# A change to a kernel

A Trainium2 kernel in raw Bass. Each change is traced through the code before it is run; then its result is given, and at the end why.

## The inputs

From the reference program:

~~~python
D_MODEL = 1024
BATCH = 1
SEQ = 512
DEPTH = 1
HEAD_DIM = 64
N_HEADS = 8
N_KV_HEADS = 2
GROUP = N_HEADS // N_KV_HEADS
WINDOW = 128
BLOCK = 128
ATTN_SCALE = HEAD_DIM ** -0.5
ATTN_WIDTH = N_HEADS * HEAD_DIM
KV_WIDTH = N_KV_HEADS * HEAD_DIM
CONV_GROUPS = 8
CONV_WIDTH = CONV_GROUPS * 64
CONV_K = 3
IN_WIDTH = ATTN_WIDTH + 2 * KV_WIDTH + 3 * CONV_WIDTH + 2 * D_MODEL
D_FF = 2816
FFN_CONV_K = 3
NORM_EPS = 1e-5
DEPTH_2 = 2
CHUNK = 64
MIX_WIDTH = D_MODEL
ATT_HEADS = 8
ATT_HEAD_DIM = 64
ATT_WIDTH = ATT_HEADS * ATT_HEAD_DIM
LEFT_CHUNKS = 8
BAND = (LEFT_CHUNKS + 1) * CHUNK
REL_CLIP = 256
RET_HEADS = 4
RET_HEAD_DIM = 128
RET_WIDTH = RET_HEADS * RET_HEAD_DIM
SPLIT_WIDTHS = (ATT_WIDTH, ATT_WIDTH, ATT_WIDTH, ATT_WIDTH,
                RET_WIDTH, RET_WIDTH, RET_WIDTH, RET_WIDTH)
IN_WIDTH_2 = sum(SPLIT_WIDTHS)
EPS = 1e-6
ROPE_BASE = 10000.0
NEG_INF = -1e30
_drawn_inputs = setup_inputs
def setup_inputs(seed=0):
    out = dict(first_inputs(seed))
    for name, value in second_inputs(seed + 1).items():
        if name != "x":
            out[name + "_2"] = value
    return out
def setup_inputs(seed=0):
    import zlib
    import numpy as np
    out = dict(_drawn_inputs(seed))
    spreads = {}
    factors = {'sinks': 7.599, 'ffn_norm': 2.922, 'rel_bias_2': 8.0, 'final_gain_2': 2.867}
    for name, (base, spread) in spreads.items():
        noise = np.random.default_rng([zlib.crc32(name.encode()), seed]).standard_normal(out[name].shape)
        drawn = base * np.exp(spread * noise) if base else spread * noise
        out[name] = __import__('jax').numpy.asarray(drawn.astype(out[name].dtype))
    for name, factor in factors.items():
        out[name] = (out[name] * factor).astype(out[name].dtype)
    return out
~~~

## The kernel

This version passes the check below. Parts that the changes do not touch are left out, as marked.

~~~python
from contextlib import ExitStack
import numpy as np
import concourse.bass as bass
from concourse import mybir
F32 = mybir.dt.float32
F32R = mybir.dt.float32r
I32 = mybir.dt.int32
ALU = mybir.AluOpType
ACT = mybir.ActivationFunctionType
P = 128
SEQ = 512
NB = SEQ // P
D = 1024
KT = D // P
D_FF = 2816
FT = D_FF // P
BAND = 639
MASKED = -1e30
NO_MAX = -3e38
EPS1, EPS2 = 1e-5, 1e-6
RET_HEADS, RET_DIM = 4, 128
IN1, BRANCH, OUT1, UP, DOWN = 0, 34, 42, 50, 94
IN2, OUT2, LAYER_UNITS = 116, 148, 40
# ... lines 24 to 38 left out
        decay = np.exp(np.abs(c - p) * log_g) * RET_DIM ** -0.5
# ... lines 40 to 45 left out
def two_pi_parts(scale):
    rest, parts = 2 * np.pi * scale, []
    for _ in range(5):
        unit = 2.0 ** (np.floor(np.log2(rest)) - 8)
        part = np.floor(rest / unit) * unit
        parts.append(float(part))
        rest -= part
    return parts
# ... lines 54 to 57 left out
):
    constants = nc.inline_tensor(shape_constants(), name="shape_constants")
    constants = constants if isinstance(constants, bass.AP) else constants.ap()
    band_rows = nc.dram_tensor("band_rows", (16, BAND + 1), F32, kind="Internal").ap()
    base = (nc.sbuf_base + 63) // 64 * 64
    K = 1024
    placed = [base]
    def keep(name, shape, dt):
        size = int(np.prod(shape[1:])) * 4
        t = nc.alloc_sbuf_tensor_at(name, shape, dt, offset=placed[0])
        placed[0] += (size + 31) // 32 * 32
        return t
    raw = keep("raw", [P, 2, 8, 256], F32)
    w_hi = keep("w_hi", [P, 4, 8, P], F32R)
    w_lo = keep("w_lo", [P, 4, 8, P], F32R)
    h = keep("h", [P, KT, SEQ], F32)
# ... lines 74 to 81 stand in the diff
    cols = keep("cols", [P, N_COLS], F32)
    taps = keep("taps", [P, 132], F32)
    gg = keep("gg", [P, KT], F32)
    sink_cols = keep("sink_cols", [P, 8], F32)
    consts = keep("consts", [P, 2], F32)
    peak = keep("peak", [P, 2, 2], F32)
    neg_peak = keep("neg_peak", [P, 2, 2], F32)
# ... lines 89 to 95 stand in the diff
        end = region + int(kb * K) + size
        assert end <= 229344, (name, end - 229344)
        return nc.alloc_sbuf_tensor_at(name, shape, dt, offset=region + int(kb * K))
# ... lines 99 to 101 left out
    bias_rows = at("bias_rows", [16, 513], F32, 18)
# ... lines 103 to 131 left out
    v2 = at("v2", [P, NB, SEQ], F32, 20)
    rq = at("rq", [P, 4, SEQ], F32, 28)
    rk = at("rk", [P, 4, SEQ], F32, 36)
# ... lines 135 to 154 stand in the diff
    aux = [nc.alloc_psum_tensor(f"aux{i}", [P, SEQ], F32) for i in range(4)]
    def sem(name):
        return nc.alloc_semaphore(name)
# ... lines 158 to 163 stand in the diff
    out_stored = sem("out_stored")
    hi_ready = sem("hi_ready")
    lo_ready = sem("lo_ready")
    unit_done = sem("unit_done")
# ... lines 168 to 176 left out
    sq_ready = sem("sq_ready")
# ... lines 178 to 184 stand in the diff
    conv_made = sem("conv_made")
# ... lines 186 to 207 left out
    g_ready = sem("g_ready")
# ... lines 209 to 214 left out
    ret_read = sem("ret_read")
# ... lines 216 to 222 stand in the diff
    angle_ready = sem("angle_ready")
    rotary_ready = sem("rotary_ready")
# ... lines 225 to 229 left out
    vector_step = sem("vector_step")
# ... lines 231 to 235 left out
        def then(self, instruction):
            self.n += 1
            instruction.then_inc(self.semaphore, 1)
        def settle(self):
            self.engine.wait_ge(self.semaphore, self.n)
# ... lines 241 to 249 left out
    def _(sp):
# ... lines 251 to 270 left out
        for i in range(11):
# ... lines 272 to 277 left out
            sp.wait_ge(lo_ready, 2 * n - 2)
            for j in range(2):
                dst = raw[:, n % 2, 4 * j:4 * j + 4, :].rearrange("p (k c) n -> p k (c n)", c=2)
                src = pair[j].rearrange("p k c n -> p k (c n)")
                sp.dma_start(dst, src).then_inc(raw_loaded[n % 2], 16)
        for layer in range(LAYERS):
# ... lines 284 to 300 stand in the diff
            sp.wait_ge(out_ready, b + 1)
            sp.dma_start(out[0, b * P:(b + 1) * P, :], out_rows[:, b, :]).then_inc(out_stored, 16)
        sp.wait_ge(out_stored, 16 * NB)
    @block.tensor
    def _(pe):
        def products(u, bank, rows, right_hi, right_lo, first, last, waits=None):
            for j, r in enumerate(rows):
# ... lines 308 to 312 left out
                done = pe.matmul(bank, lo, right_hi[j], start=False, stop=last and j == len(rows) - 1)
# ... lines 314 to 318 left out
        def project(u, phase, order=tuple(range(KT)), middle=None, hi=x_hi, lo=x_lo, ready=x_ready,
                    wait=False):
            operands_wait(u)
            bank = main[u % 4][:]
# ... lines 323 to 325 left out
            for part in range(2):
                some = order[4 * part:4 * part + 4]
                done = products(u, bank, some, [hi[:, k, :] for k in some], [lo[:, k, :] for k in some],
                                part == 0, part == 1, lambda j, part=part: tile_wait(4 * part + j))
# ... lines 330 to 338 stand in the diff
            done.then_inc(v_turned, 1)
        def mix(i, step, blocks, value, turned):
# ... lines 341 to 343 left out
            for half in range(2):
                for j, kb in enumerate(blocks):
                    done = pe.matmul(aux[3][:, half * P:(half + 1) * P], value(kb),
# ... lines 347 to 393 left out
        for u in range(IN1, BRANCH):
# ... lines 395 to 399 left out
            project(u, 0, wait=u == 0, middle=(lambda u=u: slot1(first_slot(u))) if attends else None)
# ... lines 401 to 407 stand in the diff
        for u in range(BRANCH, OUT1):
# ... lines 409 to 415 left out
            products(u, aux[u % 4][:], range(4, 8), [conv_hi[:, k, :] for k in range(4)],
                     [conv_lo[:, k, :] for k in range(4)], True, True).then_inc(unit_done, 1)
        for u in range(OUT1, UP):
            project(u, 0, hi=merged_hi, lo=merged_lo, ready=merged_ready, wait=u == OUT1)
# ... lines 420 to 426 stand in the diff
            for j in (2 * panel, 2 * panel + 1):
                half, k = j // 11, 2 * (j % 11)
                if half == 1 and k == 0 and c == 0:
                    pe.wait_ge(bank_empty, emptied(DOWN - 1))
                pe.wait_ge(g_ready, k + 2)
                for ch in range(2):
                    bank = (main if half else aux)[2 * c + ch][:]
                    done = products(u, bank, [4 * (j % 2) + ch, 4 * (j % 2) + 2 + ch],
# ... lines 435 to 441 left out
        for layer in range(LAYERS):
# ... lines 443 to 445 left out
            def ret_mix(r, layer=layer):
                n = 16 * layer + r
                head, j = divmod(r, NB)
                pe.wait_ge(ret_decayed, n + 1)
                if j == 0:
                    if n:
                        pe.wait_ge(ret_read, 4 * layer + head)
                    pe.wait_ge(v_ready, 1 + 8 * layer + 4 + head + 1)
                pe.matmul(aux[2][:, j * P:SEQ], rv[:, j, head * P:(head + 1) * P],
                          decayed[:, r % 2, 0:SEQ - j * P], start=j == 0, stop=j == NB - 1,
                          skip_group_check=True).then_inc(ret_mixed, 1)
            def ret_slot(r, layer=layer):
# ... lines 458 to 468 stand in the diff
                        pe.wait_ge(ret_decayed, n - 1)
                    if j == 0:
                        pe.wait_ge(rotated, 8 * layer + 4 + head + 1)
                    pe.matmul(aux[r % 2][:, 0:SEQ - j * P], rk[:, head, j * P:(j + 1) * P],
                              rq[:, head, j * P:SEQ], start=True, stop=True).then_inc(ret_scored, 1)
            for i in range(32):
                u = u0 + i
                def slot(s, i=i, layer=layer):
# ... lines 477 to 486 left out
                    if 24 <= s < 42:
# ... lines 488 to 505 stand in the diff
                    turn_out = i - 1
# ... lines 507 to 509 left out
                    for b in range(NB):
                        done = pe.transpose(aux[turn_out % 2][:, b * P:(b + 1) * P],
                                            scaled[:, turn_out % 2, b * P:(b + 1) * P], ident[:])
                    done.then_inc(out_turned, 1)
        pe.wait_ge(scaled_ready, KT)
        pe.wait_ge(out_copied, KT - 2)
# ... lines 516 to 526 stand in the diff
        act.dma_start(x_rows[:], x[0].rearrange("(b p) d -> p b d", p=P)).then_inc(x_loaded, 16)
# ... lines 528 to 536 left out
                      conv_w[0].rearrange("j (t p) -> (j t) p", p=P)).then_inc(vec_loaded, 16)
# ... lines 538 to 544 stand in the diff
            if u >= UNITS:
                return
            n = u // 2
            act.wait_ge(raw_loaded[n % 2], 32 * (n // 2 + 1))
            if u >= 4:
                act.wait_ge(unit_done, u - 3)
            act.activation(w_hi[:, u % 4, :, :], raw[:, n % 2, :, (u % 2) * P:(u % 2 + 1) * P],
                           ACT.Copy).then_inc(hi_ready, 1)
        def input_tile(n, k, gain, two=False):
            act.activation(x_hi[:, k, :], h[:, k, :], ACT.Copy, scale=gain).then_inc(x_hi_ready, 1)
            square(n, k, two)
        def square(n, k, two=False):
            if n >= 1:
                act.wait_ge(sq_added, n)
            if two:
# ... lines 560 to 568 stand in the diff
                negative = neg_peak[:, i % 2, half:half + 1]
                if sink is not None:
                    head = sink + half
# ... lines 572 to 589 left out
        for u in range(4):
            split(u)
        act.wait_ge(cols_ready, 1)
# ... lines 593 to 599 stand in the diff
        def attn_round(t):
            act.wait_ge(mixed_read, 4 * t + 4)
            act.activation(attn_hi[:, t, :], q1[:, t, :], ACT.Copy).then_inc(attn_hi_ready, 1)
# ... lines 603 to 641 left out
        for u in range(BRANCH, OUT1):
            m = u - BRANCH
            for g in range(2):
# ... lines 645 to 647 left out
                done = act.activation(gates[:, tile, :], gates[:, tile, :], ACT.Sigmoid,
                                      bias=cols[:, C_BIN + 18 + tile:C_BIN + 19 + tile])
            done.then_inc(gate_ready, 1)
            act.wait_ge(unit_done, u + 1)
            split(u + 4)
            act.wait_ge(merge_made, m + 1)
            act.activation(merged_hi[:, m, :], gates[:, m, :], ACT.Copy).then_inc(merged_hi_ready, 1)
        for u in range(OUT1, UP):
            m = u - OUT1
            act.wait_ge(unit_done, u + 1)
# ... lines 658 to 669 stand in the diff
            act.activation(target, up_in[:, u % 2, 2:SEQ + 2], ACT.Copy,
                           scale=taps[:, 88 + tile:89 + tile]).then_inc(conv_started, 1)
            act.wait_ge(up_made, u - UP + 1)
            if part < 2:
                act.activation(target, target, ACT.Silu).then_inc(silu_ready, 1)
            else:
# ... lines 676 to 684 stand in the diff
                    n = (0 if panel == 5 else 4) + 2 * c + ch
                    k = DOWN_ORDER[n]
                    act.wait_ge(bank_empty, DOWN + n + 1)
                    input_tile(2 * KT + n, k, gg[:, k:k + 1], two=True)
        blocks2 = lambda s: s % NB + 1
        for layer in range(LAYERS):
            u0 = IN2 + LAYER_UNITS * layer
            def slot2(s, layer=layer):
                attention_slot(s, 16 + 16 * layer, blocks2, soft2, turned2, lambda s: None)
            def ret_norm(head, layer=layer):
                act.wait_ge(ret_read, 4 * layer + head + 1)
                act.activation(squares[:, head % 2, :], rq[:, head, :], ACT.Square)\
# ... lines 697 to 725 stand in the diff
                    target = (v2 if i <= 12 else rv)[:, :, t * P:(t + 1) * P]
                    act.activation(target, aux[3][:].rearrange("p (b d) -> p b d", b=NB), ACT.Copy)\
# ... lines 728 to 748 left out
            for i in range(8):
# ... lines 750 to 756 left out
                else:
                    square(n, i)
                    if i >= 1:
                        act.wait_ge(out_turned, i)
                        act.activation(out_rows[:, :, (i - 1) * P:i * P],
                                       aux[(i - 1) % 2][:].rearrange("p (b d) -> p b d", b=NB), ACT.Copy)\
                            .then_inc(out_copied, 1)
# ... lines 764 to 771 stand in the diff
        def split(u):
            if u >= UNITS:
                return
            n = u // 2
            dve.wait_ge(hi_ready, u + 1)
            if u >= 4:
                dve.wait_ge(unit_done, u - 3)
            dve.tensor_tensor(w_lo[:, u % 4, :, :], raw[:, n % 2, :, (u % 2) * P:(u % 2 + 1) * P],
                              w_hi[:, u % 4, :, :].bitcast(F32), ALU.subtract).then_inc(lo_ready, 1)
        def input_rest(n, k, gain):
# ... lines 782 to 794 stand in the diff
            else:
                dve.scalar_tensor_tensor(target, main[u % 4][:], scale, factor[:], ALU.mult, ALU.mult)\
# ... lines 797 to 835 left out
        for k in range(KT):
            dve.wait_ge(x_turned, k + 1)
            dve.tensor_copy(h[:, k, :], main[k % 4][:]).then_inc(h_ready, 1)
            if k < 4:
                split(k)
            if k >= 1:
                dve.wait_ge(h_ready, k)
# ... lines 843 to 853 stand in the diff
                table = window[:, 256 - n * P:256]
                soften(s, n, lambda half: table, 0.125,
                       lambda half: sink_cols[:, 2 * (s // NB) + half:2 * (s // NB) + half + 1], soft1)
# ... lines 857 to 924 left out
        def add_residual(u, k, bank):
            dve.tensor_tensor(h[:, k, :], bank, h[:, k, :], ALU.add).then_inc(bank_empty, 1)
        for u in range(OUT1, UP):
            m = u - OUT1
            dve.wait_ge(unit_done, u + 1)
            split(u + 4)
            add_residual(u, m, main[u % 4][:])
            if m >= 1:
# ... lines 933 to 939 stand in the diff
            split(u + 4)
            if u == UP:
                dve.wait_ge(factor_ready, 2)
                dve.wait_ge(ident_ready, 3)
            tile = 2 * i + part % 2 + (FT if part >= 2 else 0)
            if u >= UP + 2:
                dve.wait_ge(up_made, u - UP - 1)
            apply_factor(u, up_in[:, u % 2, 2:SEQ + 2])
            target = (gate_y if part < 2 else val_y)[:, part % 2, :]
# ... lines 949 to 953 left out
            dve.scalar_tensor_tensor(target, up_in[:, u % 2, 0:SEQ], taps[:, tile:tile + 1], target,
                                     ALU.mult, ALU.add).then_inc(up_made, 1)
            if part >= 2:
                k = 2 * i + part - 2
                dve.wait_ge(up_made, u - UP + 1)
                dve.wait_ge(silu_ready, k + 1)
                dve.tensor_tensor(target, target, gate_y[:, part % 2, :], ALU.mult).then_inc(g_made, 1)
                dve.wait_ge(g_made, k + 1)
# ... lines 962 to 971 stand in the diff
                    add_residual(u, DOWN_ORDER[n], (aux if panel == 5 else main)[2 * c + ch][:])
                for ch in range(2):
                    n = (0 if panel == 5 else 4) + 2 * c + ch
# ... lines 975 to 1008 stand in the diff
                i = 16 + 16 * layer + s
                t, b = divmod(s, NB)
# ... lines 1011 to 1017 left out
            def ret_slot(r, layer=layer):
                n = 16 * layer + r
                if r < 16:
                    head, j = divmod(r, NB)
                    dve.wait_ge(ret_scored, n + 1)
                    if r >= 2:
                        dve.wait_ge(ret_mixed, n - 1)
                    width = SEQ - j * P
                    dve.tensor_tensor(decayed[:, r % 2, 0:width], aux[r % 2][:, 0:width],
                                      decay[:, head, 0:width], ALU.mult).then_inc(ret_decayed, 1)
                if r >= 4 and r % 4 == 0 and r <= 16:
# ... lines 1029 to 1057 stand in the diff
                dve.wait_ge(y_hi_ready, 8 * layer + t + 1)
                dve.tensor_tensor(y_lo[:, t, :], gate2[:, u % 4, :], y_hi[:, t, :].bitcast(F32),
                                  ALU.subtract).then_inc(y_ready, 1)
            for i in range(32):
# ... lines 1062 to 1085 stand in the diff
                    apply_factor(u, k2[:, i - 4, :])
                elif i < 12 or 20 <= i < 24:
# ... lines 1088 to 1120 left out
            for i in range(8):
# ... lines 1122 to 1128 left out
                else:
# ... lines 1130 to 1132 left out
                    dve.tensor_scalar(scaled[:, i % 2, :], h[:, i, :], cols[:, C_FGAIN + i:C_FGAIN + i + 1],
                                      None, ALU.mult).then_inc(scaled_ready, 1)
# ... lines 1135 to 1154 stand in the diff
                           pattern=[[-1, P]], channel_multiplier=1).then_inc(ident_ready, 1)
        steps.then(pool.affine_select(out=window[:], in_=window[:], compare_op=ALU.is_gt, fill=MASKED,
                                      base=0, pattern=[[1, 256]], channel_multiplier=-1))
        steps.settle()
        steps.then(pool.affine_select(out=window[:], in_=window[:], compare_op=ALU.is_ge, fill=MASKED,
                                      base=P, pattern=[[-1, 256]], channel_multiplier=1))
        steps.settle()
        pool.memset(conv_in[:, 0:2], 0.0).then_inc(ident_ready, 1)
        def add_squares(n, which, first):
            target = sum_sq[:, which, :]
# ... lines 1165 to 1167 left out
        def gather(n0, norms_read, two=False):
            for k in range(KT):
                pool.wait_ge(sq_ready, n0 + k + 1)
                if k == 0 and norms_read:
                    pool.wait_ge(norm_summed, norms_read)
                if two:
                    steps.then(add_squares(n0 + k, 1, k == 0))
                if k:
                    pool.wait_ge(sq_added, n0 + k)
                add_squares(n0 + k, 0, k == 0).then_inc(sq_added, 1)
                if two:
                    steps.settle()
# ... lines 1180 to 1185 left out
        for layer in range(LAYERS):
            pool.wait_ge(rel_loaded, 16 * (layer + 1))
            pool.memset(rel[0:64, :, 0:64], MASKED).then_inc(masked, 1)
            for n in range(8 * layer, 8 * layer + 8):
                pool.wait_ge(swap_ready, n + 1)
                if n == 0:
                    pool.wait_ge(rotary_ready, 2)
                steps.then(pool.tensor_tensor(swapped[:], swapped[:], sin_t[:], ALU.mult))
                steps.settle()
# ... lines 1195 to 1201 stand in the diff
        "w_in_2", "w_out_2", "rel_bias_2", "final_gain_2"]
_OUT = ((1, 512, 1024), "float32")
# ... lines 1204 to 1221 left out
~~~

## The check

Each version is built for the chip and then run in the instruction-level simulator with its race detector on. The run must end, and the outputs must be finite and agree with the reference within bounds. A version can fail by a data race, a semaphore race, a deadlock, NaN or inf, wrong values, a read of memory that it has not written, or a refusal by the build. The simulator fills memory that was never written with NaN and refuses most reads of bytes that still belong to an earlier tile.

## Change 1, to the kernel above

~~~diff
--- before.py
+++ after.py
@@ -74,8 +74,9 @@
     x_hi = keep("x_hi", [P, KT, SEQ], F32R)
     x_lo = keep("x_lo", [P, KT, SEQ], F32R)
     factor = keep("factor", [P, SEQ], F32)
-    factor_tmp = keep("factor_tmp", [P, SEQ], F32)
+    diagonal = keep("diagonal", [P, NB, P], F32)
     sum_sq = keep("sum_sq", [P, 2, SEQ], F32)
+    squares_at = placed[0]
     squares = keep("squares", [P, 2, SEQ], F32)
     ident = keep("ident", [P, P], F32)
     mean = keep("mean", [P, P], F32)
@@ -89,7 +90,8 @@
     total = keep("total", [P, 2, 2], F32)
     sink_exp = keep("sink_exp", [P, 2, 2], F32)
     share = keep("share", [P, 2, 2], F32)
-    r_tok = keep("r_tok", [P, NB], F32)
+    r_tok = keep("r_tok", [P, 2, NB], F32)
+    ones = keep("ones", [P, P], F32)
     region = placed[0]
     def at(name, shape, dt, kb):
         size = int(np.prod(shape[1:])) * 4
@@ -135,20 +137,19 @@
     rv = at("rv", [P, NB, SEQ], F32, 44)
     rel = at("rel", [P, 8, SEQ], F32, 52)
     decay = at("decay", [P, RET_HEADS, SEQ], F32, 68)
-    cos_t = at("cos_t", [P, SEQ], F32, 76)
-    sin_t = at("sin_t", [P, SEQ], F32, 78)
+    cos_t = at("cos_t", [P, SEQ], F32, 92)
+    sin_t = at("sin_t", [P, SEQ], F32, 94)
     soft2 = at("soft2", [P, 2, 2, SEQ], F32, 80)
     turned2 = at("turned2", [P, 2, SEQ], F32, 88)
-    straight = at("straight", [P, SEQ], F32, 92)
-    swapped = at("swapped", [P, SEQ], F32, 94)
+    straight = at("straight", [P, SEQ], F32, 76)
+    swapped = at("swapped", [P, SEQ], F32, 78)
     gate2 = at("gate2", [P, 4, SEQ], F32, 80)
     decayed = at("decayed", [P, 2, SEQ], F32, 88)
     y_hi = at("y_hi", [P, KT, SEQ], F32R, 8)
     y_lo = at("y_lo", [P, KT, SEQ], F32R, 52)
-    pos_i = at("pos_i", [P, SEQ], I32, 80)
-    angle = at("angle", [P, SEQ], F32, 82)
-    turns_i = at("turns_i", [P, SEQ], I32, 84)
-    turns_f = at("turns_f", [P, SEQ], F32, 86)
+    angle = at("angle", [P, SEQ], F32, 88)
+    turns_i = nc.alloc_sbuf_tensor_at("turns_i", [P, SEQ], I32, offset=squares_at)
+    turns_f = nc.alloc_sbuf_tensor_at("turns_f", [P, SEQ], F32, offset=squares_at + 4 * SEQ)
     out_rows = at("out_rows", [P, NB, D], F32, 28)
     scaled = at("scaled", [P, 2, SEQ], F32, 44)
     main = [nc.alloc_psum_tensor(f"main{i}", [P, SEQ], F32) for i in range(4)]
@@ -158,6 +159,7 @@
     x_loaded = sem("x_loaded")
     vec_loaded = sem("vec_loaded")
     raw_loaded = [sem("raw_loaded0"), sem("raw_loaded1")]
+    bias_loaded = sem("bias_loaded")
     band_stored = sem("band_stored")
     rel_loaded = sem("rel_loaded")
     const_loaded = sem("const_loaded")
@@ -178,7 +180,12 @@
     sq_added = sem("sq_added")
     norm_summed = sem("norm_summed")
     norm_inverted = sem("norm_inverted")
+    root_ready = sem("root_ready")
+    diagonal_ready = sem("diagonal_ready")
+    factor_spread = sem("factor_spread")
     factor_ready = sem("factor_ready")
+    decay_loaded = sem("decay_loaded")
+    pos_loaded = sem("pos_loaded")
     biased = sem("biased")
     v_turned = sem("v_turned")
     v_ready = sem("v_ready")
@@ -216,7 +223,10 @@
     ret_squared = sem("ret_squared")
     ret_summed = sem("ret_summed")
     ret_inverted = sem("ret_inverted")
-    ret_factor = sem("ret_factor")
+    ret_root_ready = sem("ret_root_ready")
+    ret_diagonal = sem("ret_diagonal")
+    ret_spread = sem("ret_spread")
+    ret_normed = sem("ret_normed")
     y_made = sem("y_made")
     y_hi_ready = sem("y_hi_ready")
     y_ready = sem("y_ready")
@@ -284,17 +294,6 @@
             n0 = (IN2 + LAYER_UNITS * layer) // 2
             for i in range(16):
                 projection(n0 + i, w_in_2[layer], IN2_PANELS[i])
-                if i == 0:
-                    sp.wait_ge(unit_done, IN2 + LAYER_UNITS * layer)
-                    sp.wait_ge(band_stored, 16)
-                    src = bass.AP(band_rows.tensor, 8 * layer * (BAND + 1),
-                                  [[1, P], [BAND + 1, 8], [1, SEQ]])
-                    sp.dma_start(rel[:], src).then_inc(rel_loaded, 16)
-                    if layer == 0:
-                        sp.dma_start(decay[:].rearrange("p h s -> p (h s)"),
-                                     constants[:, 0:RET_HEADS * SEQ]).then_inc(const_loaded, 16)
-                        sp.dma_start(pos_i[:], positions_2.rearrange("(a s) -> a s", a=1)
-                                     .to_broadcast((P, SEQ))).then_inc(const_loaded, 16)
             for i in range(4):
                 projection(n0 + 16 + i, w_out_2[layer], 256 * i)
         for b in range(NB):
@@ -330,9 +329,22 @@
                 if part == 0 and middle:
                     middle()
             done.then_inc(unit_done, 1)
-        def sum_norm(index, which, bank, count):
+        def sum_tokens(column, squared):
+            for b in range(NB):
+                done = pe.matmul(aux[3][:, column + b:column + b + 1], squared[:, b * P:(b + 1) * P],
+                                 mean[:, 0:1], start=True, stop=True)
+            return done
+        def sum_norm(count, norms=1):
             pe.wait_ge(sq_added, count)
-            pe.matmul(bank, mean[:], sum_sq[:, which, :], start=True, stop=True).then_inc(norm_summed, 1)
+            for which in range(norms):
+                done = sum_tokens(NB * which, sum_sq[:, which, :])
+            done.then_inc(norm_summed, 1)
+        def spread_factor(index):
+            pe.wait_ge(diagonal_ready, index + 1)
+            if index == 3:
+                pe.wait_ge(factor_ready, 3)
+            pe.matmul(aux[3][:], ones[:], diagonal[:].rearrange("p b s -> p (b s)"),
+                      start=True, stop=True).then_inc(factor_spread, 1)
         def turn_v(source, index, bank):
             for b in range(NB):
                 done = pe.transpose(bank[:, b * P:(b + 1) * P], source[:, b * P:(b + 1) * P], ident[:])
@@ -401,7 +413,9 @@
             if attends:
                 slot1(first_slot(u) + 1)
             if u == 0:
-                sum_norm(0, 0, aux[3][:], KT)
+                sum_norm(KT)
+            if u == 1:
+                spread_factor(0)
             if u == 6:
                 pe.wait_ge(biased, 6)
                 turn_v(v_raw, 0, aux[3])
@@ -420,7 +434,9 @@
         for u in range(UP, DOWN):
             project(u, 1, wait=u == UP)
             if u == UP:
-                sum_norm(1, 0, aux[3][:], 2 * KT)
+                sum_norm(2 * KT)
+            if u == UP + 1:
+                spread_factor(1)
         for u in range(DOWN, IN2):
             panel, c = divmod(u - DOWN, 2)
             pe.wait_ge(lo_ready, u + 1)
@@ -458,11 +474,16 @@
                 n = 16 * layer + r
                 if 1 <= r <= 16:
                     ret_mix(r - 1)
-                if r >= 6 and (r - 6) % 4 == 0 and r <= 18:
-                    head = (r - 6) // 4
+                if r >= 5 and (r - 5) % 4 == 0:
+                    head = (r - 5) // 4
                     pe.wait_ge(ret_squared, 4 * layer + head + 1)
-                    pe.matmul(aux[3][:], mean[:], squares[:, head % 2, :], start=True, stop=True)\
-                        .then_inc(ret_summed, 1)
+                    if head:
+                        pe.wait_ge(ret_normed, 4 * layer + head)
+                    sum_tokens(0, squares[:, head % 2, :]).then_inc(ret_summed, 1)
+                if r >= 7 and (r - 7) % 4 == 0:
+                    pe.wait_ge(ret_diagonal, 4 * layer + (r - 7) // 4 + 1)
+                    pe.matmul(aux[3][:], ones[:], diagonal[:].rearrange("p b s -> p (b s)"),
+                              start=True, stop=True).then_inc(ret_spread, 1)
                 if r < 16:
                     head, j = divmod(r, NB)
                     if n >= 2:
@@ -488,18 +509,19 @@
                         if s == 26:
                             pe.wait_ge(v_ready, 1 + 8 * layer + 4)
                         slot2(s - 24)
-                    if 44 <= s < 63:
-                        if s == 50:
+                    if 43 <= s < 63:
+                        if s == 49:
                             pe.wait_ge(v_ready, 1 + 8 * layer + 8)
-                        ret_slot(s - 44)
+                        ret_slot(s - 43)
                 order = tuple(DOWN_ORDER) if layer == 0 else tuple(range(KT))
                 project(u, 2 + layer, order=order, wait=i == 0, middle=lambda i=i: slot(2 * i))
                 slot(2 * i + 1)
-                if layer == 0 and i == 1:
-                    sum_norm(2, 0, aux[2][:], 3 * KT)
-                    sum_norm(3, 1, aux[3][:], 3 * KT)
-                if layer == 1 and i == 0:
-                    sum_norm(4, 0, aux[3][:], 4 * KT)
+                if i == 0:
+                    sum_norm((3 + layer) * KT, 2 - layer)
+                if i == 1:
+                    spread_factor(2 + 2 * layer)
+                if i == 2 and layer == 0:
+                    spread_factor(3)
             for i in range(8):
                 project(u0 + 32 + i, layer, hi=y_hi, lo=y_lo, ready=y_ready, wait=i == 0)
                 if layer == LAYERS - 1 and i >= 1:
@@ -516,11 +538,7 @@
         for b in range(NB):
             done = pe.transpose(aux[1][:, b * P:(b + 1) * P], scaled[:, 1, b * P:(b + 1) * P], ident[:])
         done.then_inc(out_turned, 1)
-        pe.wait_ge(sq_added, 5 * KT)
-        for b in range(NB):
-            done = pe.matmul(aux[3][:, b:b + 1], sum_sq[:, 0, b * P:(b + 1) * P], mean[:, 0:1],
-                             start=True, stop=True)
-        done.then_inc(norm_summed, 1)
+        sum_norm(5 * KT)
     @block.scalar
     def _(act):
         steps = Steps(act, scalar_step)
@@ -538,7 +556,7 @@
         act.dma_start(tap_rows[:], ffn_conv_w[0].rearrange("j (t c) -> (j t) c", c=P)
                       .rearrange("(a p) c -> p a c", a=2)).then_inc(vec_loaded, 16)
         act.dma_start(sink_cols[:], sinks.to_broadcast((P, 8))).then_inc(vec_loaded, 16)
-        act.dma_start(bias_rows[:], rel_bias_2.rearrange("l h r -> (l h) r")).then_inc(band_stored, 16)
+        act.dma_start(bias_rows[:], rel_bias_2.rearrange("l h r -> (l h) r")).then_inc(bias_loaded, 16)
         act.dma_start(consts[:], constants[:, RET_HEADS * SEQ:RET_HEADS * SEQ + 2])\
             .then_inc(const_loaded, 16)
         def split(u):
@@ -560,9 +578,12 @@
                 act.activation(squares[:, 1, :], h[:, k, :], ACT.Square,
                                scale=cols[:, C_FIN + k:C_FIN + k + 1])
             act.activation(squares[:, 0, :], h[:, k, :], ACT.Square).then_inc(sq_ready, 1)
-        def norm_factor(index, target):
+        def norm_root(index, norms):
             act.wait_ge(norm_inverted, index + 1)
-            act.activation(target, factor_tmp[:], ACT.Sqrt).then_inc(factor_ready, 1)
+            act.activation(r_tok[:, 0:norms, :], r_tok[:, 0:norms, :], ACT.Sqrt).then_inc(root_ready, 1)
+        def spread(index, target):
+            act.wait_ge(factor_spread, index + 1)
+            act.activation(target[:], aux[3][:], ACT.Copy).then_inc(factor_ready, 1)
         def exps(i, n, soft, sink=None):
             for half in range(2):
                 act.wait_ge(peak_ready, 2 * i + half + 1)
@@ -593,7 +614,8 @@
         for k in range(KT):
             act.wait_ge(h_ready, k + 1)
             input_tile(k, k, cols[:, C_MIX + k:C_MIX + k + 1])
-        norm_factor(0, factor[:])
+        norm_root(0, 1)
+        spread(0, factor)
         blocks1 = lambda s: min(s % NB + 1, 2)
         def slot1(s):
             attention_slot(s, 0, blocks1, soft1, turned1, lambda s: 2 * (s // NB))
@@ -658,12 +680,13 @@
             split(u + 4)
             act.wait_ge(bank_empty, u + 1)
             input_tile(KT + m, m, cols[:, C_FFN + m:C_FFN + m + 1])
+        norm_root(1, 1)
         for u in range(UP, DOWN):
             i, part = divmod(u - UP, 4)
             act.wait_ge(unit_done, u + 1)
             split(u + 4)
             if u == UP:
-                norm_factor(1, factor[:])
+                spread(1, factor)
             tile = 2 * i + part % 2 + (FT if part >= 2 else 0)
             act.wait_ge(bank_empty, u + 1)
             target = (gate_y if part < 2 else val_y)[:, part % 2, :]
@@ -676,9 +699,16 @@
                 k = 2 * i + part - 2
                 act.wait_ge(g_made, k + 1)
                 act.activation(g_hi[:, k, :], target, ACT.Copy).then_inc(g_hi_ready, 1)
+        act.wait_ge(g_ready, FT)
+        act.dma_start(turns_i[:], positions_2.rearrange("(a s) -> a s", a=1).to_broadcast((P, SEQ)))\
+            .then_inc(pos_loaded, 16)
         for u in range(DOWN, IN2):
             act.wait_ge(unit_done, u + 1)
             split(u + 4)
+            if u == DOWN + 7:
+                act.wait_ge(angle_ready, 2)
+                act.activation(sin_t[:], sin_t[:], ACT.Sin).then_inc(rotary_ready, 1)
+                act.activation(cos_t[:], cos_t[:], ACT.Sin).then_inc(rotary_ready, 1)
             panel, c = divmod(u - DOWN, 2)
             if panel in (5, 10):
                 for ch in range(2):
@@ -697,29 +727,36 @@
                     .then_inc(ret_squared, 1)
             def ret_root(head, layer=layer):
                 act.wait_ge(ret_inverted, 4 * layer + head + 1)
-                act.activation(factor_tmp[:], factor_tmp[:], ACT.Sqrt).then_inc(ret_factor, 1)
+                act.activation(r_tok[:, 0, :], r_tok[:, 0, :], ACT.Sqrt).then_inc(ret_root_ready, 1)
             def slot(s, layer=layer):
                 if 24 <= s < 42:
                     slot2(s - 24)
-                r = s - 44
-                if 5 <= r <= 17 and (r - 5) % 4 == 0:
-                    ret_norm((r - 5) // 4)
-                if 7 <= r <= 19 and (r - 7) % 4 == 0:
-                    ret_root((r - 7) // 4)
+                r = s - 43
+                if 4 <= r <= 16 and r % 4 == 0:
+                    ret_norm(r // 4 - 1)
+                if 6 <= r <= 18 and (r - 6) % 4 == 0:
+                    ret_root((r - 6) // 4)
+            act.wait_ge(unit_done, u0)
+            if layer == 0:
+                act.wait_ge(band_stored, 16)
+            src = bass.AP(band_rows.tensor, 8 * layer * (BAND + 1), [[1, P], [BAND + 1, 8], [1, SEQ]])
+            act.dma_start(rel[:], src).then_inc(rel_loaded, 16)
+            if layer == 0:
+                act.dma_start(decay[:].rearrange("p h s -> p (h s)"),
+                              constants[:, 0:RET_HEADS * SEQ]).then_inc(decay_loaded, 16)
             for i in range(32):
                 u = u0 + i
                 slot(2 * i)
-                act.wait_ge(unit_done, u + 1)
-                split(u + 4)
-                if layer == 0 and i == 1:
-                    norm_factor(2, swapped[:])
-                    norm_factor(3, factor[:])
-                    for which in range(2):
-                        act.wait_ge(angle_ready, which + 1)
-                        act.activation((sin_t, cos_t)[which][:], (sin_t, cos_t)[which][:], ACT.Sin)\
-                            .then_inc(rotary_ready, 1)
-                if layer == 1 and i == 0:
-                    norm_factor(4, factor[:])
+                if i != 0:
+                    act.wait_ge(unit_done, u + 1)
+                    split(u + 4)
+                if i == 0:
+                    act.wait_ge(unit_done, u + 1)
+                    split(u + 4)
+                    norm_root(2 + layer, 2 - layer)
+                    spread(2 + 2 * layer, factor)
+                    if layer == 0:
+                        spread(3, swapped)
                 if 9 <= i <= 12 or 21 <= i <= 24:
                     t = i - 9 if i <= 12 else i - 21
                     act.wait_ge(v_turned, 1 + 8 * layer + (t if i <= 12 else 4 + t) + 1)
@@ -764,8 +801,7 @@
         act.wait_ge(out_turned, KT)
         act.activation(out_rows[:, :, (KT - 1) * P:], aux[1][:].rearrange("p (b d) -> p b d", b=NB),
                        ACT.Copy).then_inc(out_copied, 1)
-        act.wait_ge(norm_inverted, 6)
-        act.activation(r_tok[:], r_tok[:], ACT.Sqrt).then_inc(factor_ready, 1)
+        norm_root(4, 1)
     @block.vector
     def _(dve):
         steps = Steps(dve, vector_step)
@@ -782,13 +818,21 @@
             dve.wait_ge(x_hi_ready, n + 1)
             dve.scalar_tensor_tensor(x_lo[:, k, :], h[:, k, :], gain, x_hi[:, k, :].bitcast(F32),
                                      ALU.mult, ALU.subtract).then_inc(x_ready, 1)
-        def invert_norm(index, bank, eps, scale=1.0):
+        def invert_norm(index, eps, two=False):
             dve.wait_ge(norm_summed, index + 1)
-            if index:
-                dve.wait_ge(factor_ready, index)
-            steps.then(dve.tensor_scalar(factor_tmp[:], bank, scale, eps, ALU.mult, ALU.add))
+            steps.then(dve.tensor_scalar(r_tok[:, 0, :], aux[3][:, 0:NB], eps, None, ALU.add))
             steps.settle()
-            dve.reciprocal(factor_tmp[:], factor_tmp[:]).then_inc(norm_inverted, 1)
+            if two:
+                steps.then(dve.scalar_tensor_tensor(r_tok[:, 1, :], r_tok[:, 0, :], EPS2,
+                                                    aux[3][:, NB:2 * NB], ALU.mult, ALU.add))
+                steps.settle()
+            norms = slice(0, 2 if two else 1)
+            dve.reciprocal(r_tok[:, norms, :], r_tok[:, norms, :]).then_inc(norm_inverted, 1)
+        def make_diagonal(which):
+            for b in range(NB):
+                done = dve.tensor_scalar(diagonal[:, b, :], ident[:], r_tok[:, which, b:b + 1], None,
+                                         ALU.mult)
+            done.then_inc(diagonal_ready, 1)
         def apply_factor(u, target, scale=None):
             if scale is None:
                 dve.tensor_tensor(target, main[u % 4][:], factor[:], ALU.mult).then_inc(bank_empty, 1)
@@ -843,11 +887,13 @@
                 input_rest(k - 1, k - 1, cols[:, C_MIX + k - 1:C_MIX + k])
         dve.wait_ge(h_ready, KT)
         input_rest(KT - 1, KT - 1, cols[:, C_MIX + KT - 1:C_MIX + KT])
-        dve.wait_ge(band_stored, 16)
+        dve.wait_ge(bias_loaded, 16)
         dve.tensor_copy(band[:, 0:383], bias_rows[:, 129:512])
         dve.tensor_copy(band[:, 383:BAND], bias_rows[:, 512:513].to_broadcast((16, 256)))
         dve.memset(band[:, BAND:BAND + 1], 0.0).then_inc(band_ready, 1)
-        invert_norm(0, aux[3][:], EPS1)
+        invert_norm(0, EPS1)
+        dve.wait_ge(root_ready, 1)
+        make_diagonal(0)
         def slot1(s):
             if s < 16:
                 n = min(s % NB + 1, 2)
@@ -933,7 +979,9 @@
                 input_rest(KT + m - 1, m - 1, cols[:, C_FFN + m - 1:C_FFN + m])
         dve.wait_ge(bank_empty, UP)
         input_rest(2 * KT - 1, KT - 1, cols[:, C_FFN + KT - 1:C_FFN + KT])
-        invert_norm(1, aux[3][:], EPS1)
+        invert_norm(1, EPS1)
+        dve.wait_ge(root_ready, 2)
+        make_diagonal(0)
         for u in range(UP, DOWN):
             i, part = divmod(u - UP, 4)
             dve.wait_ge(unit_done, u + 1)
@@ -962,10 +1010,45 @@
                 dve.wait_ge(g_hi_ready, k + 1)
                 dve.tensor_tensor(g_lo[:, k, :], target, g_hi[:, k, :].bitcast(F32), ALU.subtract)\
                     .then_inc(g_ready, 1)
+        def take_turns(coarse):
+            steps.settle()
+            steps.then(dve.tensor_scalar(turns_f[:], angle[:], 1.0 / (2 * np.pi * coarse), None, ALU.mult))
+            steps.settle()
+            steps.then(dve.tensor_copy(turns_i[:], turns_f[:]))
+            steps.settle()
+            steps.then(dve.tensor_copy(turns_f[:], turns_i[:]))
+            for part in two_pi_parts(coarse):
+                steps.settle()
+                steps.then(dve.scalar_tensor_tensor(angle[:], turns_f[:], -part, angle[:],
+                                                    ALU.mult, ALU.add))
+        def rotary_step(step):
+            if step == 0:
+                dve.wait_ge(pos_loaded, 16)
+                dve.wait_ge(const_loaded, 16)
+                steps.then(dve.tensor_copy(angle[:], turns_i[:]))
+                steps.settle()
+                steps.then(dve.tensor_scalar(angle[:], angle[:], consts[:, 0:1], None, ALU.mult))
+            elif step < 4:
+                take_turns((2.0 ** 18, 2.0 ** 9, 1.0)[step - 1])
+            else:
+                steps.settle()
+                steps.then(dve.tensor_scalar(angle[:], angle[:], float(np.float32(3.1415925)),
+                                             float(np.float32(-3.1415925)), ALU.min, ALU.max))
+                steps.settle()
+                dve.tensor_scalar(sin_t[:], angle[:], consts[:, 1:2], None, ALU.mult)\
+                    .then_inc(angle_ready, 1)
+                steps.then(dve.tensor_scalar(turns_f[:], angle[:], -1.0, None, ALU.mult))
+                steps.settle()
+                steps.then(dve.tensor_tensor(turns_f[:], turns_f[:], angle[:], ALU.max))
+                steps.settle()
+                dve.tensor_scalar(cos_t[:], turns_f[:], -1.0, float(np.float32(np.pi / 2)),
+                                  ALU.mult, ALU.add).then_inc(angle_ready, 1)
         for u in range(DOWN, IN2):
             dve.wait_ge(unit_done, u + 1)
             split(u + 4)
             panel, c = divmod(u - DOWN, 2)
+            if DOWN + 2 <= u < DOWN + 7:
+                rotary_step(u - DOWN - 2)
             if panel in (5, 10):
                 for ch in range(2):
                     n = (0 if panel == 5 else 4) + 2 * c + ch
@@ -975,34 +1058,6 @@
                     k = DOWN_ORDER[n]
                     dve.wait_ge(bank_empty, DOWN + n + 1)
                     input_rest(2 * KT + n, k, gg[:, k:k + 1])
-        def rotary_angles():
-            dve.wait_ge(const_loaded, 48)
-            steps.then(dve.tensor_copy(angle[:], pos_i[:]))
-            steps.settle()
-            steps.then(dve.tensor_scalar(angle[:], angle[:], consts[:, 0:1], None, ALU.mult))
-            for coarse in (2.0 ** 18, 2.0 ** 9, 1.0):
-                steps.settle()
-                steps.then(dve.tensor_scalar(turns_f[:], angle[:], 1.0 / (2 * np.pi * coarse), None,
-                                             ALU.mult))
-                steps.settle()
-                steps.then(dve.tensor_copy(turns_i[:], turns_f[:]))
-                steps.settle()
-                steps.then(dve.tensor_copy(turns_f[:], turns_i[:]))
-                for part in two_pi_parts(coarse):
-                    steps.settle()
-                    steps.then(dve.scalar_tensor_tensor(angle[:], turns_f[:], -part, angle[:],
-                                                        ALU.mult, ALU.add))
-            steps.settle()
-            steps.then(dve.tensor_scalar(angle[:], angle[:], float(np.float32(3.1415925)),
-                                         float(np.float32(-3.1415925)), ALU.min, ALU.max))
-            steps.settle()
-            dve.tensor_scalar(sin_t[:], angle[:], consts[:, 1:2], None, ALU.mult).then_inc(angle_ready, 1)
-            steps.then(dve.tensor_scalar(turns_f[:], angle[:], -1.0, None, ALU.mult))
-            steps.settle()
-            steps.then(dve.tensor_tensor(turns_f[:], turns_f[:], angle[:], ALU.max))
-            steps.settle()
-            dve.tensor_scalar(cos_t[:], turns_f[:], -1.0, float(np.float32(np.pi / 2)), ALU.mult, ALU.add)\
-                .then_inc(angle_ready, 1)
         for layer in range(LAYERS):
             u0 = IN2 + LAYER_UNITS * layer
             def slot2(s, layer=layer):
@@ -1029,29 +1084,39 @@
                     head = r // 4 - 1
                     dve.wait_ge(ret_mixed, 16 * layer + r)
                     dve.tensor_copy(rq[:, head, :], aux[2][:]).then_inc(ret_read, 1)
+                if 5 <= r <= 17 and (r - 5) % 4 == 0:
+                    head = (r - 5) // 4
+                    dve.wait_ge(ret_summed, 4 * layer + head + 1)
+                    steps.then(dve.tensor_scalar(r_tok[:, 0, :], aux[3][:, 0:NB], 8.0, EPS2,
+                                                 ALU.mult, ALU.add))
+                    steps.settle()
+                    dve.reciprocal(r_tok[:, 0, :], r_tok[:, 0, :]).then_inc(ret_inverted, 1)
                 if 6 <= r <= 18 and (r - 6) % 4 == 0:
                     head = (r - 6) // 4
-                    dve.wait_ge(ret_summed, 4 * layer + head + 1)
-                    if head:
-                        dve.wait_ge(ret_factor, 4 * layer + head)
-                    steps.then(dve.tensor_scalar(factor_tmp[:], aux[3][:], 8.0, EPS2, ALU.mult, ALU.add))
-                    steps.settle()
-                    dve.reciprocal(factor_tmp[:], factor_tmp[:]).then_inc(ret_inverted, 1)
+                    dve.wait_ge(ret_root_ready, 4 * layer + head + 1)
+                    for b in range(NB):
+                        done = dve.tensor_scalar(diagonal[:, b, :], ident[:], r_tok[:, 0, b:b + 1], None,
+                                                 ALU.mult)
+                    done.then_inc(ret_diagonal, 1)
                 if 7 <= r <= 19 and (r - 7) % 4 == 0:
                     head = (r - 7) // 4
-                    dve.wait_ge(ret_factor, 4 * layer + head + 1)
-                    steps.then(dve.tensor_tensor(rq[:, head, :], rq[:, head, :], factor_tmp[:], ALU.mult))
-                    steps.settle()
+                    dve.wait_ge(ret_spread, 4 * layer + head + 1)
+                    dve.tensor_tensor(rq[:, head, :], aux[3][:], rq[:, head, :], ALU.mult)\
+                        .then_inc(ret_normed, 1)
             def slot(s):
                 if 24 <= s < 42:
                     if s == 24:
                         dve.wait_ge(masked, layer + 1)
                     slot2(s - 24)
-                if s >= 44:
-                    ret_slot(s - 44)
+                if s >= 43:
+                    if s == 43 and layer == 0:
+                        dve.wait_ge(decay_loaded, 16)
+                    ret_slot(s - 43)
             def gate_tile(t, u, layer=layer):
                 dve.wait_ge(silu_ready, 2 * 11 + 8 * layer + t + 1)
                 source = q2[:, t, :] if t < 4 else rq[:, t - 4, :]
+                if t >= 4:
+                    dve.wait_ge(ret_normed, 4 * layer + t - 3)
                 dve.tensor_tensor(gate2[:, u % 4, :], gate2[:, u % 4, :], source, ALU.mult)\
                     .then_inc(y_made, 1)
             def gate_rest(t, u, layer=layer):
@@ -1062,24 +1127,15 @@
                 u = u0 + i
                 slot(2 * i)
                 dve.wait_ge(unit_done, u + 1)
-                if i != 1 or layer != 0:
-                    split(u + 4)
-                if i == 0 and layer == 0:
-                    rotary_angles()
-                    dve.wait_ge(unit_done, u0 + 2)
-                    split(u0 + 5)
-                    invert_norm(2, aux[2][:], EPS1)
-                    dve.wait_ge(norm_summed, 4)
-                    dve.wait_ge(factor_ready, 3)
-                    steps.then(dve.tensor_scalar(factor_tmp[:], aux[2][:], EPS1, EPS2, ALU.add, ALU.mult))
-                    steps.settle()
-                    steps.then(dve.tensor_tensor(factor_tmp[:], aux[3][:], factor_tmp[:], ALU.add))
-                    steps.settle()
-                    dve.reciprocal(factor_tmp[:], factor_tmp[:]).then_inc(norm_inverted, 1)
-                    dve.wait_ge(factor_ready, 4)
-                if i == 0 and layer == 1:
-                    invert_norm(4, aux[3][:], EPS2)
-                    dve.wait_ge(factor_ready, 5)
+                split(u + 4)
+                if i == 0:
+                    invert_norm(2 + layer, EPS2 if layer else EPS1, two=layer == 0)
+                    dve.wait_ge(root_ready, 3 + layer)
+                    make_diagonal(1 - layer)
+                    dve.wait_ge(factor_ready, 3 + 2 * layer)
+                    if layer == 0:
+                        make_diagonal(0)
+                        dve.wait_ge(factor_ready, 4)
                 if i < 4:
                     apply_factor(u, q2[:, i, :], 0.125)
                 elif i < 8:
@@ -1135,20 +1191,18 @@
             if layer < LAYERS - 1:
                 dve.wait_ge(bank_empty, emptied(u0 + 39))
                 input_rest(3 * KT + 7, 7, cols[:, C_GAIN + KT + 7:C_GAIN + KT + 8])
-        dve.wait_ge(norm_summed, 6)
-        steps.then(dve.tensor_scalar(r_tok[:], aux[3][:, 0:NB], EPS2, None, ALU.add))
-        steps.settle()
-        dve.reciprocal(r_tok[:], r_tok[:]).then_inc(norm_inverted, 1)
-        dve.wait_ge(factor_ready, 6)
+        invert_norm(4, EPS2)
+        dve.wait_ge(root_ready, 5)
         dve.wait_ge(out_copied, KT)
         for b in range(NB):
-            dve.tensor_scalar(out_rows[:, b, :], out_rows[:, b, :], r_tok[:, b:b + 1], None, ALU.mult)\
+            dve.tensor_scalar(out_rows[:, b, :], out_rows[:, b, :], r_tok[:, 0, b:b + 1], None, ALU.mult)\
                 .then_inc(out_ready, 1)
     @block.gpsimd
     def _(pool):
         steps = Steps(pool, pool_step)
         steps.then(pool.memset(ident[:], 0.0))
         steps.then(pool.memset(mean[:], 1.0 / D))
+        steps.then(pool.memset(ones[:], 1.0))
         steps.then(pool.memset(window[:], 0.0))
         steps.settle()
         pool.affine_select(out=ident[:], in_=ident[:], compare_op=ALU.not_equal, fill=1.0, base=0,
@@ -1195,7 +1249,7 @@
                 pool.wait_ge(straight_ready, n + 1)
                 target = (rq if n % 8 < 4 else rk)[:, n % 4, :]
                 pool.tensor_tensor(target, straight[:], swapped[:], ALU.add).then_inc(rotated, 1)
-            gather((3 + layer) * KT, 4 + layer)
+            gather((3 + layer) * KT, 3 + layer)
     block_cm.__exit__(None, None, None)
 _INS = ["x", "mix_norm", "w_in", "b_in", "sinks", "conv_w", "w_attn_branch", "w_conv_branch", "w_out",
         "ffn_norm", "w_up", "ffn_conv_w", "w_down", "final_norm", "positions_2", "norm_gain_2",
~~~

### Trace

1. Hunks in order.
 - SBUF: `factor_tmp` becomes `diagonal`. `squares_at` is recorded, `r_tok` goes to [P,2,4], and `ones` is new.
 - Region: `cos_t`/`sin_t` go to 92/94 and `straight`/`swapped` to 76/78. `angle` goes to 88, and `turns_i`/`turns_f` lie over `squares`.
 - Semaphores for bias, root, diagonal, spread, decay, positions and ret are new.
 - SP loses the rel, decay and position loads. ACT issues them.
 - PE: norms become token columns in `aux[3]`, then a `ones` × `diagonal` matmul. The ret slots start at s=43, the ret sum moves to r=5, the spread sits at r=7, and the `v_ready` wait is at s=49.
 - ACT: `norm_root`, `spread`, Sin at DOWN+7, and `ret_norm` and `ret_root` shifted.
 - DVE: `invert_norm`, `make_diagonal`, rotary steps in DOWN, ret normalising from PSUM.
 - Pool: `ones` memset and the gather argument `3 + layer`.

2. Space. `ones` adds 512 bytes. `r_tok` goes from 16 to 32 bytes, both padded to 32. `diagonal` is 4·128·4 = 2048 bytes, as `factor_tmp` was. Growth is 512 bytes, and omitted declarations prevent a total.

3. Is the spread the right algebra? `diagonal[p,b,s] = ident[p,s]*r_tok[p,b]`. The ones matmul gives r[s,b] on every partition, at column b·128+s. The sums use `squared` as stationary and `mean[:, 0:1]` as moving, giving one value per token. Each column is a complete start/stop matmul, and the Trainium skill's PSUM page says a clear of bits leaves data in place, so earlier columns survive. The double norm computes a = m1+EPS1, then a·EPS2+m2, which matches the removed formula. Index 2 takes `make_diagonal(1)` into `factor`, and index 3 takes row 0 into `swapped`. The destinations agree with the former ones.

4. Are the counts consistent? `norm_summed` reaches 1, 2, 3, 4, 5. `norm_root` indices 0..4 raise `root_ready` to 5, and DVE waits 1, 2, 3, 4, 5. Diagonals are made for indices 0, 1, 2, 3, 4. `factor_ready` is 3 then 4 in layer 0 and 5 in layer 1, matching `3+2*layer` and the extra wait for 4. Pool's `3 + layer` equals the number of sums before each gather.

5. Does the layer-0 norm stall? DVE at i=0 needs PE's spreads at i=1 and i=2. Weights for u0+1 and u0+2 were split four units earlier, and their main banks are free from the previous phase. PE reaches both spreads without DVE's next split. `spread_factor(3)` waits `factor_ready` 3, so ACT has read `aux[3]`. The cycle does not form.

6. `ones` before use: its memset is counted before `steps.settle()`, and the ident select that raises `ident_ready` follows. DVE reads `ident` after `x_turned`, whose transposes used it. The first spread follows through `diagonal_ready`.

7. Rotary over `squares`. ACT waits `g_ready` FT=22 before the DMA. The second norm was consumed long before that. DVE waits `pos_loaded` 16 and runs five steps at DOWN+2..DOWN+6. ACT waits `angle_ready` 2 at DOWN+7, while squares are next written at panel 5, u=DOWN+10. `cos_t`'s last operation reads `turns_f` and raises `angle_ready` to 2. This overlap is ordered. `turned2` and `decayed` occupy 88..92, clear of `sin_t`/`cos_t` at 92..96.

8. Band and loads. `bias_loaded` now carries the bias DMA alone. The band store's increment is in lines left out. ACT's rel load waits `unit_done` u0, which frees the 52..68 range, and `decay_loaded` is waited on at s=43.

9. Ret schedule for head 0. DVE copies `rq` at r=4 (s=47), ACT squares at s=47, PE sums at r=5 (s=48), and DVE inverts at s=48. ACT roots at s=49, and DVE builds the diagonal at s=49. PE spreads at s=50, and DVE multiplies at s=50. Later sums wait `ret_normed`, so one head's spread is read before the next sum.

10. Who else holds `aux[3]` at s=48? ACT copies the turned retention values: `if 9 <= i <= 12 or 21 <= i <= 24`, `t = i-21`, source `aux[3][:]`. The last copy, t=3, is at i=24, after `act.wait_ge(unit_done, u + 1)` for i=24. PE raises that count only after `middle`, which is `slot(48)`. So the t=3 copy always comes after PE's slot 48.

11. Does anything hold the s=48 sum back? The guard is `if s == 49: pe.wait_ge(v_ready, 1 + 8 * layer + 8)`. It used to stand at s=50, where the old r=6 sum was. The sum is now at r=5, so it is issued one slot before the guard. `ret_mix(4)`, issued earlier in the same slot, waits `1+8*layer+4+1+1`, which covers retention tiles t=0 and t=1 only. `ret_squared` head 1 comes from ACT's slot 47, which follows the t=2 copy at i=23. Tile t=2 is safe and t=3 is not covered.

12. Where is the t=3 transpose? PE's exact line is left out, but it must precede the s=49 wait or that wait cannot finish.
 - Turned before the s=48 sum: the sum overwrites columns 0..3 that ACT has not copied. DVE's read of `aux[3][:, 0:NB]` after `ret_summed` also has no printed order with ACT's copy of the same bank. The Trainium skill's PSUM page makes two engines in one bank and quadrant a collision, even for reads.
 - Turned after the sum: the transpose writes columns that DVE reads at r=5. No printed PE wait between them covers `ret_inverted`. The producer of tile 3's raw value ran in DVE's i=23 step, before that read.
 Either placement leaves `aux[3]` unprotected.

13. Later heads: sums at r=9, 13, 17 follow the guard and `ret_normed`, and `gate_tile` also waits `ret_normed`. The hazard is confined to head 0 of each layer.

14. The norm counts and the rotary overlap hold. The fault is the head-0 sum at s=48 ahead of the tile-3 guard at s=49. The forecast is an unordered access or bank conflict on `aux[3]`, with corrupted retention values as the alternative symptom. The left-out transpose line decides which pair is reported.

Verdict before the run: it fails with a data race (chance of passing: 17 in 100).

### Result

The version failed with a data race.

~~~text
PsumBankConflict: PSUM bank conflict (core 0): Activation READ(aux3) and the earlier DVE READ(aux3) both use PSUM bank 7, partitions 0-31, and nothing orders them: the earlier instruction is DVE instruction #938 and engine Activation is only synchronized with DVE instructions through #936.
Prior Instruction I-11057 : DVE TensorScalarPtr wait:S[ret_summed]>=1 out=[dt.float32@r_tok_71_set:[[8, 128], [1, 4]]] in=[dt.float32@aux3_set:[[512, 128], [1, 4]], 8, 0.000001] op0=AluOpType.mult reverse0=False op1=AluOpType.add reverse1=False apply_transpose=False is_tensor_scalar_addr=False is_scalar_tensor_tensor=False is_tensor_tensor_scan=False negate_second_output=False  update:S[vector_step]++1
Current Instruction I-8350 : ACT Activation wait:S[v_turned]>=9 out=[dt.float32@rv_108_set+384:[[2048, 128], [512, 4], [1, 128]]] in=[dt.float32@aux3_set:[[512, 128], [1, 512]], 0, 1, 0] func=ActivationFunctionType.Copy  update:S[v_ready]++1
~~~

## Trying a fix

Steps 10 to 12 found this. `v_turned` >= 9 marks the Activation read as the layer-0 t=3 copy; DVE #938, waiting `ret_summed` >= 1, reads head 0's sum. The sum needs the s=49 guard before it; a guard at s=48 would deadlock, so sum and inversion move to r=6.

~~~diff
--- before.py
+++ after.py
@@ -475,6 +475,6 @@
                 if 1 <= r <= 16:
                     ret_mix(r - 1)
-                if r >= 5 and (r - 5) % 4 == 0:
-                    head = (r - 5) // 4
+                if r >= 6 and (r - 6) % 4 == 0:
+                    head = (r - 6) // 4
                     pe.wait_ge(ret_squared, 4 * layer + head + 1)
                     if head:
@@ -1085,6 +1085,6 @@
                     dve.wait_ge(ret_mixed, 16 * layer + r)
                     dve.tensor_copy(rq[:, head, :], aux[2][:]).then_inc(ret_read, 1)
-                if 5 <= r <= 17 and (r - 5) % 4 == 0:
-                    head = (r - 5) // 4
+                if 6 <= r <= 18 and (r - 6) % 4 == 0:
+                    head = (r - 6) // 4
                     dve.wait_ge(ret_summed, 4 * layer + head + 1)
                     steps.then(dve.tensor_scalar(r_tok[:, 0, :], aux[3][:, 0:NB], 8.0, EPS2,
~~~

The s=49 guard now precedes head 0's sum, so `v_ready` orders ACT's last copy before the sum and, through `ret_summed`, before DVE's read. Sums fall at r=6, 10, 14, 18, still four per layer, each before its spread at r=7, 11, 15, 19. DVE inverts, then waits for ACT's root of the same slot. The risks are a cycle through left-out ACT lines and a later fault that this stop hid; both look small. Chance of passing: 84 in 100.

The patched version passed the check.

The run confirms the patched version on this check, though it was not run on a chip. The patch cures the fault: PE's `if s == 49` wait comes before head 0's sum, so DVE's read follows ACT's copy through `ret_summed`. It gives up the slot between DVE's inversion and its diagonal, and puts each head's sum one slot later. The forecast's word on a cycle rested on left-out ACT lines. The two hunks were tested only together.

## Why change 1 failed

The deciding rule, from the message and the Trainium skill's PSUM page, is that two engines in one bank and quadrant need an order, reads included. Before the change, sum and guard both stood at `s == 50`, guard first. A chip risks a collision and wrong reads. If the tile is transposed before the sum, columns 0 to 3 are also overwritten before ACT's copy; that PE line is left out.

The trace in hindsight. The forecast was right, by the right cause. Step 11 decided it by setting the sum's slot against the guard's, and step 12 named the two reads that the message reports. One detail in step 11 is false: "`ret_squared` head 1 comes from ACT's slot 47". The first sum has head 0 and waits for count 1 in layer 0; ACT's `ret_norm(r // 4 - 1)` at r=4 is head 0. Whether the transpose preceded the sum, step 12 rightly tied to a left-out line. Steps 7 and 8 rested partly on left-out placements and on the unseen band store, and step 11's order after the t=2 copy on ACT's left-out slot call. The pass does not test step 13, which confined the hazard to head 0 of each layer, because the patch moved every head's sum; that step rests on the printed slots and waits.

To carry over. When a PSUM use is moved to another slot, recount its slot against the wait that guards the same bank, and check that every other engine's access to that bank and quadrant, even a read against a read, is ordered with it.
